# A change to a kernel

A Trainium2 kernel in Tile. Each change is traced through the code before it is run; then its result is given, and at the end why.

## The inputs

From the reference program:

~~~python
D_MODEL = 1024
BATCH = 1
SEQ = 1024
DEPTH = 1
EPS = 1e-6
POOL_WINDOWS = (2, 4, 8, 16)
N_POOL_GROUPS = len(POOL_WINDOWS)
POOL_WIDTH = D_MODEL // 2
POOL_GC = POOL_WIDTH // N_POOL_GROUPS
HEAD_DIM = 64
N_Q_HEADS = (D_MODEL // 2) // HEAD_DIM
N_KV_HEADS = 2
GROUP = N_Q_HEADS // N_KV_HEADS
ATTN_WIDTH = N_Q_HEADS * HEAD_DIM
KV_WIDTH = N_KV_HEADS * HEAD_DIM
WINDOW = 128
BLOCK = 128
NEG_INF = -1e30
ROPE_THETA = 500000.0
ROT_DIM = HEAD_DIM // 4
N_BRANCHES = 2
GATE_WIDTH = N_BRANCHES * D_MODEL
IN_SPLITS = (POOL_WIDTH, POOL_WIDTH + ATTN_WIDTH, POOL_WIDTH + ATTN_WIDTH + KV_WIDTH,
             POOL_WIDTH + ATTN_WIDTH + 2 * KV_WIDTH)
IN_WIDTH = POOL_WIDTH + ATTN_WIDTH + 2 * KV_WIDTH + GATE_WIDTH
D_FF = 4 * D_MODEL
kernel_name = "hybrid_pool_swa_sink_gated_block"
_drawn_inputs = setup_inputs
def setup_inputs(seed: int = 0) -> dict:
    key = jax.random.key(seed)
    ks = jax.random.split(key, 16)
    nrm = jax.random.normal
    f32 = jnp.float32
    def gain(k):
        return 1.0 + 0.1 * nrm(k, (DEPTH, D_MODEL), f32)
    return {
        "x": nrm(ks[0], (BATCH, SEQ, D_MODEL), f32),
        "g_mix_pre": gain(ks[1]),
        "w_in": nrm(ks[2], (DEPTH, D_MODEL, IN_WIDTH), f32) * D_MODEL ** -0.5,
        "b_in": 0.02 * nrm(ks[3], (DEPTH, IN_WIDTH), f32),
        "w_pool": nrm(ks[4], (DEPTH, N_POOL_GROUPS, POOL_GC, POOL_GC), f32) * POOL_GC ** -0.5,
        "pool_scale": 1.0 + 0.1 * nrm(ks[5], (DEPTH, POOL_WIDTH), f32),
        "attn_sinks": 0.5 * nrm(ks[6], (DEPTH, N_Q_HEADS), f32),
        "w_branch_pool": nrm(ks[7], (DEPTH, POOL_WIDTH, D_MODEL), f32) * POOL_WIDTH ** -0.5,
        "w_branch_attn": nrm(ks[8], (DEPTH, ATTN_WIDTH, D_MODEL), f32) * ATTN_WIDTH ** -0.5,
        "w_out": nrm(ks[9], (DEPTH, D_MODEL, D_MODEL), f32) * D_MODEL ** -0.5,
        "g_mix_post": gain(ks[10]),
        "g_mlp_pre": gain(ks[11]),
        "w_up": nrm(ks[12], (DEPTH, D_MODEL, D_FF), f32) * D_MODEL ** -0.5,
        "w_down": nrm(ks[13], (DEPTH, D_FF, D_MODEL), f32) * D_FF ** -0.5,
        "g_mlp_post": gain(ks[14]),
    }
def setup_inputs(seed=0):
    import zlib
    import numpy as np
    out = dict(_drawn_inputs(seed))
    spreads = {}
    factors = {'b_in': 3.3, 'attn_sinks': 8.0}
    for name, (base, spread) in spreads.items():
        noise = np.random.default_rng([zlib.crc32(name.encode()), seed]).standard_normal(out[name].shape)
        drawn = base * np.exp(spread * noise) if base else spread * noise
        out[name] = __import__('jax').numpy.asarray(drawn.astype(out[name].dtype))
    for name, factor in factors.items():
        out[name] = (out[name] * factor).astype(out[name].dtype)
    return out
~~~

## The kernel

This version passes the check below. Parts that the changes do not touch are left out, as marked.

~~~python
import numpy as np
from contextlib import ExitStack
import concourse.bass as bass
import concourse.tile as tile
from concourse import mybir
from concourse._compat import with_exitstack
F32 = mybir.dt.float32
F32R = mybir.dt.float32r
AF = mybir.ActivationFunctionType
ALU = mybir.AluOpType
AX = mybir.AxisListType
P = 128
S = 1024
D = 1024
NT = S // P
NK = D // P
EPS = 1e-6
NEG = -1e30
WINDOWS = (2, 4, 8, 16)
NH = 8
HD = 64
ROT = 16
THETA = 500000.0
F = 4096
NF = F // P
HEAD_ORDER = (0, 4, 1, 5, 2, 6, 3, 7)
SOFT_ORDER = (0, 1, 4, 5, 2, 3, 6, 7)
PASSES = ((0, 0), (0, 1), (1, 0))
C_ID = 0
C_MASK = C_ID + P
C_COS = C_MASK + 2 * P
C_SIN = C_COS + NT * 8
C_CNT = C_SIN + NT * 8
C_N = C_CNT + 16
V_G = 0
V_BU = V_G + 8
V_BG = V_BU + 4
V_PS = V_BG + 16
V_ONE = V_PS + 4
V_N = V_ONE + 1
@with_exitstack
def block_kernel(ctx: ExitStack, tc, xt, x, consts, vecs, sinks, b_qkv, g_post, g_mlp, g_mlp_post,
                 w_qkv, w_u, w_g, w_pool, w_bp, w_ba, w_o, w_up, w_dn, x1_dram, spill, f_dram, out):
    nc = tc.nc
    act, dve, pool, pe = nc.scalar, nc.vector, nc.gpsimd, nc.tensor
    cp = ctx.enter_context(tc.tile_pool(name="cp", bufs=1))
    bcp = ctx.enter_context(tc.tile_pool(name="bcp", bufs=2))
    st = ctx.enter_context(tc.tile_pool(name="st", bufs=3))
    wp = ctx.enter_context(tc.tile_pool(name="wp", bufs=6))
    sp = ctx.enter_context(tc.tile_pool(name="sp", bufs=3))
    psa_pool = tc.tile_pool(name="psa", bufs=1, space=bass.MemoryType.PSUM)
    psum = {"pool": psa_pool.__enter__(), "bufs": {"sc": 1, "at": 3, "mm": 3}}
    z_dram, y_dram, yp_dram = (spill[i:j] for i, j in ((0, 16), (16, 20), (20, 24)))
    cnt = [0]
    def nm(s):
        cnt[0] += 1
        return f"{s}_{cnt[0]}"
    def stage(shape):
        return st.tile([P] + shape, F32, tag="st", name=nm("st"))
    def wslot(shape):
        return wp.tile([P] + shape, F32R, tag="wh", name=nm("wh"))
    yp_pool = tc.tile_pool(name="yy", bufs=4, side="right")
    yy = yp_pool.__enter__()
    ga_ = ctx.enter_context(tc.tile_pool(name="ga", bufs=6))
    ap_pool = tc.tile_pool(name="ap", bufs=1)
    ap_ = ap_pool.__enter__()
    def at(tag, bufs, shape, dt=F32):
        return ap_.tile([P] + shape, dt, tag=tag, name=nm(tag), bufs=bufs)
    def bank(tag, shape=None):
        return psum["pool"].tile([P] + (shape or [512]), F32, tag=tag, name=nm(tag), bufs=psum["bufs"][tag])
    def small(n=8, tag="sm"):
        return sp.tile([P, n], F32, tag=tag, name=nm(tag))
    def flat(t):
        return t.rearrange("p a b -> p (a b)")
    def f32(ap):
        return ap.bitcast(F32)
    def split(hi, lo, src, eng=dve):
        act.copy(hi, src)
        eng.tensor_tensor(lo, src, f32(hi), ALU.subtract)
    def rsqrt(out_r, sums, n):
        s = small()
        act.activation(s[:, :n], sums, AF.Sqrt, scale=1.0 / D, bias=eps)
        ms = small()
        dve.tensor_scalar(ms[:, :n], sums, 1.0 / D, EPS, ALU.mult, ALU.add)
        r = small()
        dve.reciprocal(r[:, :n], s[:, :n])
        t = small()
        if n == 1:
            dve.scalar_tensor_tensor(t[:, :1], r[:, :1], r[:, :1], ms[:, :1], ALU.mult, ALU.mult)
        else:
            dve.tensor_tensor(t[:, :n], r[:, :n], r[:, :n], ALU.mult)
            dve.tensor_tensor(t[:, :n], t[:, :n], ms[:, :n], ALU.mult)
        dve.tensor_scalar(t[:, :n], t[:, :n], -0.5, 1.5, ALU.mult, ALU.add)
        dve.tensor_tensor(out_r, r[:, :n], t[:, :n], ALU.mult)
    ROOT_D = D ** -0.5
    def rsqrt_sum(out_r, a, b, n=1):
        s = small()
        ms = small()
        if n == 1:
            act.activation(s[:, :1], a, AF.Sqrt, bias=b)
            dve.tensor_tensor(ms[:, :1], a, b, ALU.add)
        else:
# ... lines 103 to 114 left out
    cst = cp.tile([P, C_N], F32, name="cst")
    vec = cp.tile([P, V_N], F32, name="vec")
    snk = cp.tile([P, NH], F32, name="snk")
    nsnk = cp.tile([P, NH], F32, name="nsnk")
    r1 = cp.tile([P, NT], F32, name="r1")
    eps = cp.tile([P, 1], F32, name="eps")
    dve.memset(eps, EPS)
    pad = sp.tile([P, 32], F32, name="pad", bufs=1)
    dve.memset(pad, 0.0)
    warm = small(1, "warm")
    act.activation(warm, eps, AF.Identity)
    ident = cst[:, C_ID:C_ID + P]
    from_prev = cst[:, C_MASK:C_MASK + P].bitcast(mybir.dt.uint32)
    own_t = cst[:, C_MASK + P:C_MASK + 2 * P]
    neg = cp.tile([P, 1], F32, name="neg")
    dve.memset(neg, NEG)
    def bcast(src, n):
        t = bcp.tile([P, 1024], F32, tag="bc", name=nm("bc"))
        nc.sync.dma_start(t[:, :n], src.unsqueeze(0).broadcast_to([P, n]))
        return t
    xpool = tc.tile_pool(name="xp", bufs=16, side="right", reuse_waits="tile")
    xp = xpool.__enter__()
    xs_ = []
    wq, wkv = [], []
    nc.sync.dma_start(vec, vecs)
    def mm_q(n, k, bq):
        for j, (xh, h) in enumerate(PASSES):
            pe.matmul(bq, xs_[k][n // 4][:, xh, n % 4 * P:(n % 4 + 1) * P], wq[k][:, h, :],
                      start=k == 0 and j == 0, stop=k == NK - 1 and j == 2)
    def mm_kv(n, k, joint=False):
        for j, (xh, h) in enumerate(PASSES):
            pe.matmul(bkv[n // 2 * 2][:, n % 2, :], xs_[k][n // 4][:, xh, n % 4 * P:(n % 4 + 1) * P],
                      wkv[k // 2][:, h, k % 2, :], start=k == 0 and j == 0 and not (joint and n % 2),
                      stop=k == NK - 1 and j == 2 and not (joint and n % 2 == 0))
    bq01 = bank("sc", [2, 512])
    bq = {0: bq01[:, 0, :], 1: bq01[:, 1, :], 2: bank("mm"), 3: bank("mm")}
    bkv = {0: bank("at", [2, 256]), 2: bank("at", [2, 256])}
    bss = bank("at", [NT])
    sq = at("qkv", 4, [S])
    ones = vec[:, V_ONE:V_ONE + 1]
    for k in range(NK):
        xs = at("s4", 4, [S])
        ws = stage([768])
        if k < 2:
            nc.sync.dma_start(xs[:, :512], xt[k][:, :512])
            nc.sync.dma_start(ws, w_qkv[k])
            nc.sync.dma_start(xs[:, 512:], xt[k][:, 512:])
        else:
            nc.sync.dma_start(xs, xt[k])
            nc.sync.dma_start(ws, w_qkv[k])
        halves_ = [xp.tile([P, 2, 512], F32R, tag="x", name=nm("x")) for _ in range(2)]
        gk = vec[:, V_G + k:V_G + k + 1]
        q = wslot([2, 512]) if k < 6 else ga_.tile([P, 2, 512], F32R, tag="ga", name=nm("wq"))
        if k % 2 == 0:
            wkv.append(ga_.tile([P, 2, 2, 256], F32R, tag="ga", name=nm("wkv")))
        kv = wkv[-1]
        for th, t in enumerate(halves_):
            c = slice(th * 512, (th + 1) * 512)
            act.activation(t[:, 0, :], xs[:, c], AF.Identity, scale=gk)
            dve.scalar_tensor_tensor(t[:, 1, :], xs[:, c], gk, f32(t[:, 0, :]), ALU.mult, ALU.subtract)
            if th == 0:
                split(q[:, 0, :], q[:, 1, :], ws[:, :512])
                split(kv[:, 0, k % 2, :], kv[:, 1, k % 2, :], ws[:, 512:])
        if k == 0:
            act.activation(sq, xs, AF.Square)
        else:
            act.activation(xs, xs, AF.Square)
            (pool if k < NK - 1 else dve).tensor_tensor(sq, sq, xs, ALU.add)
        xs_.append(halves_)
        wq.append(q)
        for n in range(4):
            mm_q(n, k, bq[n])
        for n in range(4):
            mm_kv(n, k, joint=True)
    nc.sync.dma_start(cst, consts)
    nc.sync.dma_start(snk, sinks.unsqueeze(0).broadcast_to([P, NH]))
    bq_b = bcast(b_qkv, 768)
    dve.tensor_scalar(nsnk, snk, -1.0, None, ALU.mult)
    for n in range(NT):
        pe.matmul(bss[:, n:n + 1], sq[:, n * P:(n + 1) * P], ones, start=n == 0, stop=n == NT - 1)
    rsqrt(r1, bss[:, :NT], NT)
    khi = at("khi", 1, [S], F32R)
    klo = at("klo", 1, [S], F32R)
    vs, dvs = {}, {}
    y = [[None, None], [None, None]]
    for th in range(2):
        for kh in range(2):
            y[th][kh] = yy.tile([P, 2, 512], F32, tag="y", name=nm("y"))
    qts = {}
    tfs = {}
    def pre_qkv(n):
        tf = y[1][n - 2].rearrange("p a b -> p (a b)") if n in (2, 3) else at("qkv", 4, [1024])
        tfs[n] = tf
        t = tf[:, :768].rearrange("p (h d) -> p h d", d=HD)
        rn = r1[:, n:n + 1]
        dve.scalar_tensor_tensor(tf[:, :512], bq[n], rn, bq_b[:, :512], ALU.mult, ALU.add)
        dve.scalar_tensor_tensor(tf[:, 512:768], bkv[n // 2 * 2][:, n % 2, :], rn, bq_b[:, 512:768], ALU.mult, ALU.add)
        c = cst[:, C_COS + 8 * n:C_COS + 8 * n + 8].unsqueeze(1).unsqueeze(1).broadcast_to([P, 10, 2, 8])
        s = cst[:, C_SIN + 8 * n:C_SIN + 8 * n + 8].unsqueeze(1).unsqueeze(1).broadcast_to([P, 10, 2, 8])
        rot = t[:, :10, :ROT].rearrange("p h (a b) -> p h a b", a=2)
        a = tf[:, 768:928].rearrange("p (h a b) -> p h a b", a=2, b=8)
        b = sp.tile([P, 10, 2, 8], F32, tag="rb", name=nm("rb"), bufs=1)
        eng = pool if n else dve
        eng.tensor_tensor(a, rot, c, ALU.mult)
        eng.tensor_tensor(b, rot, s, ALU.mult)
        eng.tensor_tensor(rot[:, :, 0, :], a[:, :, 0, :], b[:, :, 1, :], ALU.subtract)
        eng.tensor_tensor(rot[:, :, 1, :], a[:, :, 1, :], b[:, :, 0, :], ALU.add)
    def post_qkv(n):
        tf = tfs[n]
        t = tf[:, :768].rearrange("p (h d) -> p h d", d=HD)
        bt, bk = (bank("at" if n < 2 else "mm") for _ in range(2))
        for m in range(4):
            pe.transpose(bt[:, m * P:(m + 1) * P], tf[:, m * P:(m + 1) * P], ident)
        pe.transpose(bk[:, :P], tf[:, 512:640], ident)
        qt = at("qt", 2, [2, 512], F32R)
        split(qt[:, 0, :], qt[:, 1, :], bt)
        ks = slice(n * P, (n + 1) * P)
        split(khi[:, ks], klo[:, ks], bk[:, :P])
        vt = at("v", 4, [2, 3, HD], F32R)
        pool.memset(f32(vt[:, :, 1, :]), 0.0)
        split(vt[:, 0, ::2, :], vt[:, 1, ::2, :], t[:, 10:12, :], pool)
        vs[n] = vt.rearrange("p l a d -> p l (a d)")
        qts[n] = qt
        if n:
            dt_ = at("dv", 3, [2, 3, HD], F32R)
            dv = tf[:, 768:896].rearrange("p (a d) -> p a d", d=HD)
            pool.tensor_tensor(dv, t[:, 10:12, :], tfs.pop(n - 1)[:, 640:768].rearrange("p (a d) -> p a d", d=HD),
                               ALU.subtract)
            pool.memset(f32(dt_[:, :, 1, :]), 0.0)
            split(dt_[:, 0, ::2, :], dt_[:, 1, ::2, :], dv, pool)
            dvs[n] = dt_.rearrange("p l a d -> p l (a d)")
    scores, soft = {}, {}
    SCALE = HD ** -0.5
    def score(n, g):
        qt = qts[n]
        k0 = max(n - 1, 0) * P
        nk = 2 * P if n else P
        s4 = at("sc4", 4, [4, P])
        if g == 0:
            soft[n] = tuple(sp.tile([P, NH], F32, tag=t, name=nm(t)) for t in ("nmx", "es", "den"))
        nmx = soft[n][0]
        sb = bank("sc", [2, 2, 256])
        with tc.high_priority():
            for i in range(2):
                m = 2 * g + i
                for j, (qx, kx) in enumerate(((0, klo), (1, khi), (0, khi))):
                    for kv in range(2):
                        r = slice(kv * HD, (kv + 1) * HD)
                        pe.matmul(sb[:, kv, i, :nk], qt[r, qx, m * P:(m + 1) * P], kx[r, k0:k0 + nk],
                                  start=j == 0, stop=j == 2)
        heads = sb.rearrange("p a b k -> p (a b) k")
        act.copy(s4, heads[:, :, nk - P:nk])
        prev = heads[:, :, :P] if n else neg.unsqueeze(1).broadcast_to([P, 4, P])
        dve.copy_predicated(s4, from_prev.unsqueeze(1).broadcast_to([P, 4, P]), prev)
        gs = slice(4 * g, 4 * g + 4)
        dve.tensor_reduce(nmx[:, gs], s4, AX.X, ALU.max)
        dve.scalar_tensor_tensor(nmx[:, gs], nmx[:, gs], -SCALE, nsnk[:, gs], ALU.mult, ALU.min)
        scores[n, g] = s4
    probs = {}
    def attend_t(n, g):
        s4 = scores.pop((n, g))
        nmx, es, den = soft[n]
        gs = slice(4 * g, 4 * g + 4)
        dve.tensor_tensor(es[:, gs], snk[:, gs], nmx[:, gs], ALU.add)
        act.activation(es[:, gs], es[:, gs], AF.Exp)
        for j in range(4):
            h = 4 * g + j
            act.activation(s4[:, j], s4[:, j], AF.Exp, scale=SCALE, bias=nmx[:, h:h + 1], accum_out=den[:, h:h + 1])
        dve.tensor_tensor(den[:, gs], den[:, gs], es[:, gs], ALU.add)
        dve.reciprocal(den[:, gs], den[:, gs])
        dve.tensor_tensor(s4, s4, den[:, gs].unsqueeze(2).broadcast_to([P, 4, P]), ALU.mult)
        b = bank("at", [4, P])
        for j in range(4):
            pe.transpose(b[:, j], s4[:, j], ident)
        pt = at("s4", 4, [2, 4, P], F32R)
        split(pt[:, 0], pt[:, 1], b)
        pc = None
        if n:
            pc = at("s4", 4, [2, 4, P], F32R)
            for h in range(2):
                pool.tensor_tensor(pc[:, h], f32(pt[:, h]), own_t.unsqueeze(1).broadcast_to([P, 4, P]), ALU.mult)
        probs[n, g] = pt, pc
    def attend_v(n, g):
        pt, pc = probs.pop((n, g))
        yb = bank("at", [2, P])
        parts = ((vs[n - 1], pt), (dvs[n], pc)) if n else ((vs[0], pt),)
        mms = [(v, p, kv, j) for v, p in parts for kv in range(2) for j in PASSES]
        mms.sort(key=lambda e: (e[1] is pc, e[3][1]))
        for j, (v, p, kv, (vh, ph)) in enumerate(mms):
            pe.matmul(yb.rearrange("p m q -> p (m q)"), v[:, vh, kv * HD:kv * HD + P],
                      p[:, ph, 2 * kv:2 * kv + 2].rearrange("p i q -> p (i q)"), start=j == 0, stop=j == len(mms) - 1)
        c = (n % 4) * P
        act.copy(y[n // 4][g][:, :, c:c + P], yb)
    def attend(n, g):
        attend_t(n, g)
        attend_v(n, g)
    def qkv_tile(n):
        bq[n] = bank("mm")
        if n % 2 == 0:
            bkv[n] = bank("mm", [2, 256])
        for k in range(NK):
            mm_q(n, k, bq[n])
        for k in range(NK):
            mm_kv(n, k)
    rb = bcp.tile([P, 1024], F32, tag="bc", name="rb_all")
    def make_rb():
        for th in range(2):
            b = bank("at")
            for i in range(4):
                n = 4 * th + i
                pe.matmul(b[:, i * P:(i + 1) * P], r1[:, n:n + 1].broadcast_to([P, P]), ident,
                          start=True, stop=True)
            act.copy(rb[:, th * 512:(th + 1) * 512], b)
    def load_w(src, shape):
        ws = stage(shape)
        nc.sync.dma_start(ws, src)
        hi, lo = wslot(shape), wslot(shape)
        split(hi, lo, ws)
        return hi, lo
    def mm_fm(bs, whi, wlo, rhs, nk):
        for k in range(nk):
            for th in range(2):
                for hl in range(2):
                    pe.matmul(bs[th], whi[:, k, :], rhs(k, hl, th), start=k == 0 and hl == 0, stop=False)
            for th in range(2):
                pe.matmul(bs[th], wlo[:, k, :], rhs(k, 0, th), start=False, stop=k == nk - 1)
    def xr(k, hl, th):
        return xs_[k][th][:, hl, :]
    OPERAND = {1: "B11", 2: "B21", 3: "B22", 4: "T4", 5: "T1", 6: "T2", 7: "T3"}
    class Pairs:
        def __init__(self, src, big, result, close_first, close0, close1):
            self.src, self.big, self.result = src, big, result
            self.close_first, self.close0, self.close1 = close_first, close0, close1
            self.X = {n: [None] * 4 for n in OPERAND.values()}
            self.raw, self.w, self.sums, self.f0, self.b1 = {}, {}, {}, {}, {}
        def load(self, f, t=None):
            t = stage([NK, P]) if t is None else t
            nc.sync.dma_start(t, self.src[f])
            self.raw[f] = t
        def operand(self, p, i):
            r0, r1_ = self.raw[2 * p], self.raw.get(2 * p + 1)
            if i in (5, 6, 3):
                if p not in self.sums:
                    self.sums[p] = ga_.tile([P, 2, 4, P], F32, tag="ga", name=nm("ws"))
# ... lines 359 to 369 left out
            else:
                src = r0[:, :4] if i == 1 else r0[:, 4:] if i == 2 else r1_[:, 4:]
            t = self.big([2, 4, P]) if i in (5, 6, 7) and p else wslot([2, 4, P])
            split(t[:, 0], t[:, 1], src)
            self.w[p, i] = t
        def prepare(self, p):
            self.load(2 * p)
            self.operand(p, 1)
            self.operand(p, 2)
        def mm(self, b, p, i, kts=range(4), after=False):
            w, xo = self.w[p, i], self.X[OPERAND[i]]
            for kt in kts:
                for j, (wh, xh) in enumerate(PASSES):
                    pe.matmul(b, w[:, wh, kt, :], xo[kt][:, xh, :], start=not after and kt == 0 and j == 0,
                              stop=kt == 3 and j == 2, skip_group_check=after)
        def m1(self, p, b, f=None):
            self.b1[p] = b
            self.mm(b, p, 1)
            self.f0[p] = self.result() if f is None else f
            act.copy(self.f0[p][:, 512:], b)
        def m2(self, p):
            b = self.b1.pop(p)
            self.mm(b, p, 2, after=True)
            self.close_first(self.f0[p][:, :512], b)
        def rest(self, p, f1, b6, b7, b5, done=(), then=None, b4=None):
            f0 = self.f0.pop(p)
            u2 = f0[:, 512:]
            if 6 not in done:
                self.mm(b6, p, 6)
            dve.tensor_tensor(u2, u2, b6, ALU.add)
            if p in self.b1:
                self.f0[p] = f0
                self.m2(p)
            if 7 not in done:
                self.mm(b7, p, 7)
            v7 = f1[:, 512:] if b4 is None else f1[:, :512]
            dve.tensor_tensor(v7, u2, b7, ALU.add)
            if then:
                then()
            self.mm(b5, p, 5)
            dve.tensor_tensor(f1[:, 512:], v7, b5, ALU.add)
            if b4 is None:
                self.mm(b7, p, 4, after=True)
                dve.tensor_tensor(f1[:, :512], u2, b7, ALU.add)
            else:
                self.mm(b4, p, 4)
                dve.tensor_tensor(v7, v7, b4, ALU.add)
            self.close1(2 * p + 1, f1)
            self.mm(b5, p, 3, after=True)
            dve.tensor_tensor(u2, u2, b5, ALU.add)
            self.close0(2 * p, f0)
    pre_qkv(0)
    pre_qkv(1)
    post_qkv(0)
    score(0, 0)
    score(0, 1)
    post_qkv(1)
    pre_qkv(2)
    pre_qkv(3)
    for n in range(NT):
        if n + 4 < NT:
            qkv_tile(n + 4)
        if n:
            score(n, 1)
        attend(n, 0)
        if n + 1 < NT:
            score(n + 1, 0)
        attend(n, 1)
        if n % 4 == 3:
            for kh in range(2):
                nc.sync.dma_start(y_dram[n // 4 * 2 + kh], flat(y[n // 4][kh]))
        if n == 1:
            make_rb()
        if n + 2 < NT:
            post_qkv(n + 2)
        if n + 4 < NT:
            pre_qkv(n + 4)
    us = {}
    def pool_u(gi):
        whi, wlo = load_w(w_u[gi], [NK, P])
        u = ga_.tile([P, S], F32, tag="ga", name=nm("u"))
        for th in range(2):
            sl = slice(th * 512, (th + 1) * 512)
            b = bank("mm")
            for k in range(NK):
                for j, (xh, h) in enumerate(PASSES):
                    pe.matmul(b, (whi, wlo)[h][:, k, :], xr(k, xh, th), start=k == 0 and j == 0,
                              stop=k == NK - 1 and j == 2)
            dve.tensor_tensor(u[:, sl], b, rb[:, sl], ALU.mult)
        act.activation(u, u, AF.Identity, bias=vec[:, V_BU + gi:V_BU + gi + 1])
        us[gi] = u
    def ar(shape):
        return ga_.tile([P] + shape, F32R, tag="ga", name=nm("ar"))
    wps = stage([4, P])
    nc.sync.dma_start(wps, w_pool)
    wpt = ar([2, 4, P])
    split(wpt[:, 0], wpt[:, 1], wps)
    d = {}
    def pool_in(gi):
        w = WINDOWS[gi]
        u = us[gi]
        src, step = u, 1
        while step < w:
            t = flat(yy.tile([P, 2, 512], F32, tag="y", name=nm("t")))
            dve.tensor_tensor(t[:, step:], src[:, step:], src[:, :S - step], ALU.add)
            dve.tensor_copy(t[:, :step], src[:, :step])
            src, step = t, 2 * step
        dve.scalar_tensor_tensor(u[:, w - 1:], src[:, w - 1:], 1.0 / w, u[:, w - 1:], ALU.mult, ALU.subtract)
        dve.tensor_tensor(src[:, :w - 1], src[:, :w - 1], cst[:, C_CNT:C_CNT + w - 1], ALU.mult)
        dve.tensor_tensor(u[:, :w - 1], src[:, :w - 1], u[:, :w - 1], ALU.subtract)
        dhi, dlo = ar([S]), ar([S])
        split(dhi, dlo, u)
        d[gi] = dhi, dlo
    def pool_mix(gi):
        dhi, dlo = d.pop(gi)
        yt = us.pop(gi)
        for th in range(2):
            sl = slice(th * 512, (th + 1) * 512)
            b = bank("at")
            pe.matmul(b, wpt[:, 0, gi, :], dhi[:, sl], start=True, stop=False)
            pe.matmul(b, wpt[:, 0, gi, :], dlo[:, sl], start=False, stop=False)
            pe.matmul(b, wpt[:, 1, gi, :], dhi[:, sl], start=False, stop=True)
            act.activation(yt[:, sl], b, AF.Identity, scale=vec[:, V_PS + gi:V_PS + gi + 1])
        nc.scalar.dma_start(yp_dram[gi], yt)
    pool_u(3)
    pool_in(3)
    pool_u(2)
    pool_u(1)
    pool_mix(3)
    pool_in(2)
    pool_u(0)
    pool_mix(2)
    pool_in(1)
    pool_in(0)
    ap_pool.__exit__(None, None, None)
    psa_pool.__exit__(None, None, None)
    psum["pool"] = ctx.enter_context(tc.tile_pool(name="ps", bufs=4, space=bass.MemoryType.PSUM,
                                                reuse_waits="tile"))
    psum["bufs"] = {"at": 4, "mm": 4}
    gp_pool = tc.tile_pool(name="gp", bufs=17, reuse_waits="tile")
    gp = gp_pool.__enter__()
    def g32(shape):
        return gp.tile([P] + shape, F32, tag="g", name=nm("g"))
    def gr(shape):
        return gp.tile([P] + shape, F32R, tag="g", name=nm("gr"))
    def gate_first(f, b):
        dve.tensor_tensor(f, b, rb[:, :512], ALU.mult)
    def gate_close(m, f):
        act.activation(f, f, AF.Sigmoid, bias=vec[:, V_BG + m:V_BG + m + 1])
        nc.scalar.dma_start(z_dram[m], f)
    def gate_close0(m, f):
        dve.tensor_tensor(f[:, 512:], f[:, 512:], rb[:, 512:], ALU.mult)
        gate_close(m, f)
    def gate_close1(m, f):
        dve.tensor_tensor(f, f, rb, ALU.mult)
        gate_close(m, f)
    def gate_result():
        return flat(yy.tile([P, 2, 512], F32, tag="y", name=nm("z")))
    gt = Pairs(w_g, ar, gate_result, gate_first, gate_close0, gate_close1)
    for kt in range(4):
        for n, (k, th) in (("B11", (kt, 0)), ("B21", (4 + kt, 0)), ("B22", (4 + kt, 1))):
            gt.X[n][kt] = xs_[k][th]
    def build_gate(kt):
        ab = []
        for k in (kt, 4 + kt):
            t = g32([S]) if kt < 3 else ga_.tile([P, S], F32, tag="ga", name=nm("xr"))
            nc.sync.dma_start(t, xt[k])
            ab.append(t)
        act.activation(ab[0], ab[0], AF.Identity, scale=vec[:, V_G + kt:V_G + kt + 1])
        gb = vec[:, V_G + 4 + kt:V_G + 5 + kt]
        a0, a1, b0, b1 = (t[:, th * 512:(th + 1) * 512] for t in ab for th in range(2))
        dve.tensor_tensor(a0, a1, a0, ALU.subtract)
# ... lines 542 to 544 left out
        for name, src in (("T2", b1), ("T1", a0), ("T3", a1), ("T4", b0)):
            if kt == 3:
                t = xp.tile([P, 2, 512], F32R, tag="x", name=nm(name))
# ... lines 548 to 554 left out
    build_gate(0)
    gt.m1(0, bank("mm"))
    gt.m1(1, bank("mm"))
    build_gate(1)
    pool_mix(1)
# ... lines 560 to 563 left out
    gt.prepare(3)
    gt.m1(2, bank("mm"))
    gt.m2(2)
    build_gate(3)
    gt.prepare(4)
    for p in (3, 4):
        gt.m1(p, bank("mm"), g32([S]))
        gt.m2(p)
    asp = [[None, None], [None, None]]
    def load_attn():
        for kh in range(2):
            for th in range(2):
                ws = stage([2, 512])
                nc.sync.dma_start(flat(ws), y_dram[2 * th + kh])
                hi = xp.tile([P, 2, 512], F32R, tag="x", name=nm("yahi"))
                lo = xp.tile([P, 2, 512], F32R, tag="x", name=nm("yalo"))
                split(hi, lo, ws)
                asp[th][kh] = (hi, lo)
    NG0 = 5
    for p in range(8):
        gt.load(2 * p)
        gt.load(2 * p + 1, g32([NK, P]) if p > 2 else None)
        for i in (6, 7, 5, 4, 3) if p < NG0 else (1, 6, 2, 7, 5, 4, 3):
            gt.operand(p, i)
        tag = "at" if p % 2 == 0 else "mm"
        if p >= NG0:
            gt.m1(p, bank(tag))
        gt.rest(p, gate_result(), bank(tag), bank(tag), bank(tag), then=load_attn if p == 7 else None)
    def gate_load(m):
        t = g32([S])
        nc.sync.dma_start(t, z_dram[m])
        return t
    def branch(w, rhs, z):
        whi, wlo = load_w(w, [4, P])
        bs = [bank("mm"), bank("mm")]
        mm_fm(bs, whi, wlo, rhs, 4)
        for th in range(2):
            sl = slice(th * 512, (th + 1) * 512)
            dve.tensor_tensor(z[:, sl], z[:, sl], bs[th], ALU.mult)
        return z
    za = [branch(w_ba[m], lambda k, hl, th: asp[th][k // 2][hl][:, k % 2, :], gate_load(8 + m)) for m in range(8)]
    ysp = []
    for kt in range(4):
        ws = stage([S])
        nc.sync.dma_start(ws, yp_dram[kt])
        hi = xp.tile([P, S], F32R, tag="x", name=nm("yphi"))
        lo = xp.tile([P, S], F32R, tag="x", name=nm("yplo"))
# ... lines 611 to 613 left out
    def merge(m, zp):
        mt = []
        for th in range(2):
            sl = slice(th * 512, (th + 1) * 512)
            (pool if m < 6 else dve).tensor_tensor(zp[:, sl], zp[:, sl], za[m][:, sl], ALU.add)
            t = ar([2, 512]) if th == 1 and 1 <= m <= 6 else gr([2, 512])
            split(t[:, 0, :], t[:, 1, :], zp[:, sl])
            mt.append(t)
        mg.append(mt)
    wos = []
    def load_wo(k, tile_):
        s_ = stage([D])
        nc.sync.dma_start(s_, w_o[k])
        hi, lo = tile_("wohi"), tile_("wolo")
        split(hi, lo, s_)
        wos.append((hi, lo))
    def wo_early(name):
        return yy.tile([P, D], F32R, tag="y", name=nm(name))
    for m in range(8):
# ... lines 633 to 635 left out
        if m < 7:
            merge(m, zp)
    xpool.__exit__(None, None, None)
    xqpool = tc.tile_pool(name="xq", bufs=4, side="right", reuse_waits="tile")
    xq = xqpool.__enter__()
    opool = tc.tile_pool(name="wo", bufs=12, side="right", reuse_waits="tile")
    wo = opool.__enter__()
    for k in range(2, NK):
# ... lines 644 to 647 left out
        load_wo(k, lambda name: wo.tile([P, D], F32R, tag="wo", name=nm(name)))
    def mean_sq(src_halves, junk_halves):
        a = small(2, "sq")
        for i in range(2):
            act.activation(junk_halves[i], src_halves[i], AF.Square, scale=ROOT_D, accum_out=a[:, i:i + 1])
        b = small()[:, :1]
        dve.tensor_scalar(b, a[:, 0:1], EPS, None, ALU.add)
        r = small(1, "rr")
        rsqrt_sum(r, a[:, 1:2], b)
        return r
    def halves(t):
        return t[:, :512], t[:, 512:]
    hs = [None] * NT
    obs = {}
    def out_mm(n, ks):
        th, i = n // 4, n % 4
        if n not in obs:
            tag = "at" if n in (0,) else "mm"
            obs[n] = bank(tag), bank(tag)
        for k in ks:
            for hl in range(2):
                l = mg[k][th][:, hl, i * P:(i + 1) * P]
                for whl in range(2 - hl):
                    for dj in range(2):
                        pe.matmul(obs[n][dj], l, wos[k][whl][:, dj * 512:(dj + 1) * 512],
                                  start=k == 0 and hl == 0 and whl == 0, stop=k == NK - 1 and hl == 1)
    def out_post(n):
        bs = obs.pop(n)
        xs = stage([D])
        nc.sync.dma_start(xs, x[n])
        t = xq.tile([P, D], F32, tag="x1", name=nm("x1"))
        r = mean_sq(bs, halves(t))
        for dj in range(2):
            sl = slice(dj * 512, (dj + 1) * 512)
            dve.scalar_tensor_tensor(t[:, sl], bs[dj], r, gpost_b[:, sl], ALU.mult, ALU.mult)
        dve.tensor_tensor(t, t, xs, ALU.add)
        nc.sync.dma_start(x1_dram[n], t)
        hs[n] = t, xs
    def out_norm(n):
        t, xs = hs[n]
        r = mean_sq(halves(t), halves(xs))
        dve.scalar_tensor_tensor(t, t, r, gmlp_b, ALU.mult, ALU.mult)
        hs[n] = t
    raw = [None] * 4
    def tr_block(th, k):
        b = bank("at", [4, P])
        for i in range(4):
            pe.transpose(b[:, i, :], hs[4 * th + i][:, k * P:(k + 1) * P], ident)
        return flat(b)
    def build_first():
        for kt in range(4):
            raw[kt] = g32([2, 512])
            for h, name in ((0, "B11"), (1, "B21")):
                b = tr_block(0, 4 * h + kt)
                t = gr([2, 512])
                split(t[:, 0, :], t[:, 1, :], b)
                act.copy(raw[kt][:, h, :], b)
                X[name][kt] = t
    def build_second(kt):
# ... lines 707 to 709 left out
        else:
            tmp = ga_.tile([P, 2, 512], F32, tag="ga", name=nm("tt"))
# ... lines 712 to 718 left out
        for name, src in (("T2", t2), ("T1", r11), ("T3", t3), ("B22", b22), ("T4", r21)):
            if name == "B22":
                t = ar([2, 512])
            else:
                t = (yy.tile([P, 2, 512], F32R, tag="y", name=nm(name)) if kt == 0 else
                     fp.tile([P, 2, 512], F32R, tag="T", name=nm(name)))
            split(t[:, 0, :], t[:, 1, :], src)
            X[name][kt] = t
    def up_close_first(f, b):
        act.activation(f, b, AF.Relu)
    f_odd = {}
    def up_close0(m, f):
        act.activation(f[:, 512:], f[:, 512:], AF.Relu)
        act.activation(f, f, AF.Square)
        def store():
            g = f_odd.pop(m + 1)
            t = g32([2, 512])
            s4 = bcp.tile([P, 1024], F32, tag="bc", name=nm("s4"))[:, :512]
# ... lines 737 to 740 left out
            fd = f_dram[m // 2]
            q = nc.sync if m < NF - 2 else nc.scalar
            q.dma_start(fd[:, 4:6, :], t)
            q.dma_start(fd[:, 0:2, :], f.rearrange("p (a b) -> p a b", b=512))
# ... lines 745 to 747 left out
    def flush():
        while stores:
            stores.pop()()
    def up_close1(m, f):
        act.activation(f, f, AF.Relu)
        act.activation(f, f, AF.Square)
        f_odd[m] = f
        nc.scalar.dma_start(f_dram[m // 2][:, 2:4, :], f.rearrange("p (a b) -> p a b", b=512))
    def up_big(shape):
        return xq.tile([P] + shape, F32R, tag="x1", name=nm("wx"))
    up = Pairs(w_up, up_big, lambda: g32([S]), up_close_first, up_close0, up_close1)
    X = up.X
    for ks in (range(NK - 1), range(NK - 1, NK)):
        out_mm(0, ks)
        out_mm(1, ks)
# ... lines 763 to 765 left out
    out_norm(1)
    for n in range(2, NT):
        if n == 5:
            out_mm(n, range(0))
            build_first()
            out_mm(n, range(0, NK))
        else:
            out_mm(n, range(NK))
        out_post(n)
        out_norm(n)
        if n == 5:
            for p in range(3):
                up.prepare(p)
    opool.__exit__(None, None, None)
    fpool = tc.tile_pool(name="fp", bufs=12, side="right", reuse_waits="tile")
    fp = fpool.__enter__()
    gfin_b = bcast(g_mlp_post, D)
    NP = NF // 2
    NF0 = 5
    A_OF = {1: 0, 7: 1, 2: 2, 4: 3, 5: 4, 6: 5, 3: 6}
    B_OF = {"B11": (0, 0), "B12": (0, 1), "B21": (1, 0), "B22": (1, 1)}
    NS = NF // 4
# ... lines 788 to 790 left out
    def f_block(c, s_):
        return f_rows[s_, c]
    def w_block(name, s_):
        h, dj = B_OF[name]
        return w_rows[s_, h][:, :, dj * 512:(dj + 1) * 512]
    up.prepare(3)
    up.prepare(4)
    up.load(0)
    up.load(1)
    for p in range(4):
        up.m1(p, bank("mm"))
    def first_kt(kt):
        up.mm(b6, 0, 6, (kt,))
        up.mm(b7, 0, 7, (kt,))
    build_second(0)
    up.m2(0)
    up.m1(4, bank("mm"))
    build_second(1)
    up.operand(0, 6)
    up.m2(1)
    b6, b7 = bank("at"), bank("at")
    build_second(2)
    for i in (7, 5, 4, 3):
# ... lines 814 to 822 left out
    def load_pair(p):
        up.load(2 * p)
        up.load(2 * p + 1, g32([NK, P]))
    load_pair(1)
    up.rest(0, ga_.tile([P, S], F32, tag="ga", name="f1_first"), b6, b7, bank("at"), done=(6, 7),
            b4=bank("mm"))
    for p in range(1, NP):
        first = p < NF0
        for i in (6, 7, 5, 4, 3) if first else (1, 6, 2, 7, 5, 4, 3):
            up.operand(p, i)
        tag = "at" if p % 2 == 0 else "mm"
        if p == NP - 1:
            for s_, (ft, wt) in ((0, (stage([2, 512]), stage([2, 512]))), (1, (stage([2, 512]), g32([2, 512]))),
# ... lines 836 to 855 left out
    rpool = tc.tile_pool(name="rp", bufs=24, side="right", reuse_waits="tile")
    rp = rpool.__enter__()
    dl = ctx.enter_context(tc.tile_pool(name="dl", bufs=16, reuse_waits="tile"))
    def acc4(name):
        return [dl.tile([P, 512], F32, tag="acc", name=nm(name), bufs=16) for _ in range(4)]
    def raw_tile():
        return dl.tile([P, 2, 512], F32, tag="raw", name=nm("raw"), bufs=4)
    sq = sp.tile([P, 2, NT], F32, tag="fsq", name="fsq", bufs=1)
    rr = sp.tile([P, NT], F32, tag="frr", name="frr", bufs=1)
    junk = dl.tile([P, 512], F32, tag="junk", name="junk", bufs=1)
    res, xf = {}, {}
    def resident(name, s_):
        t = rp.tile([P, 2, 512], F32, tag="w", name=nm(name))
        nc.sync.dma_start(t, w_block(name, s_))
        res[name, s_] = t
    def streamed(name, s_):
        t = raw_tile()
        nc.sync.dma_start(t, w_block(name, s_))
        return t
# ... lines 875 to 908 left out
    def down_mm(i, s_, bs, after, order):
        for s2, k2, t in order:
            fo, wo_ = opers[i, s2]
            for j, (fh, wh) in enumerate(PASSES):
                pe.matmul(bs[t], fo[fh][:, k2, t * P:(t + 1) * P], wo_[wh][:, k2, :],
                          start=not after and s2 == 0 and k2 == 0 and j == 0,
                          stop=s2 == NS - 1 and k2 == 1 and j == 2, skip_group_check=after)
    def fin_sq(n, dj, v):
        act.activation(junk, v, AF.Square, scale=ROOT_D, accum_out=sq[:, dj, n:n + 1])
    def fin_gain(dj, o, v):
        dve.tensor_tensor(o, v, gfin_b[:, dj * 512:(dj + 1) * 512], ALU.mult)
    def fin_half(n, dj, v):
        fin_sq(n, dj, v)
        fin_gain(dj, v, v)
    def load_x1(n):
        t = rp.tile([P, 2, 512], F32, tag="w", name=nm("xf"))
        nc.sync.dma_start(flat(t), x1_dram[n])
        xf[n] = t
    def add_eps(ns, dj):
        dve.tensor_scalar(sq[:, dj, ns], sq[:, dj, ns], EPS, None, ALU.add)
    def fin_out(n, hv):
        if n not in xf:
            t = stage([2, 512])
            nc.sync.dma_start(flat(t), x1_dram[n])
            xf[n] = t
        for dj in (1, 0):
            o = xf[n][:, dj, :]
            dve.scalar_tensor_tensor(o, hv[dj][n % 4], rr[:, n:n + 1], o, ALU.mult, ALU.add)
            (nc.scalar if dj and n == NT - 1 else nc.sync).dma_start(out[n][:, dj * 512:(dj + 1) * 512], o)
    PRODUCTS = (1, 5, 2, 3, 6, 7, 4)
    LATE = 3
# ... lines 940 to 942 left out
    AHEAD = 2
# ... lines 944 to 1002 left out
    bq = b_in[512:1024].reshape(NH, HD)[list(HEAD_ORDER)].reshape(512)
    def fm(w, nm_):
        kk = w.shape[0] // P
        return c(w.reshape(kk, P, nm_, P).transpose(2, 1, 0, 3))
# ... lines 1007 to 1043 left out
def kernel(**inputs):
# ... lines 1045 to 1048 left out
    for name, arr in _layout(inputs):
        arrays[f"in_{name}_dram"] = np.ascontiguousarray(arr)
        args.append(nc.dram_tensor(f"in_{name}_dram", arr.shape, F32, kind="ExternalInput").ap())
    x1 = nc.dram_tensor("x1_dram", (NT, P, D), F32, kind="Internal").ap()
    spill = nc.dram_tensor("spill_dram", (24, P, S), F32, kind="Internal").ap()
    fd = nc.dram_tensor("f_dram", (NF // 2, P, 7, 512), F32, kind="Internal").ap()
    out = nc.dram_tensor("out_0_dram", (NT, P, D), F32, kind="ExternalOutput").ap()
# ... lines 1056 to 1060 left out
~~~

## The check

Each version is built for the chip and then run in the instruction-level simulator with its race detector on. The run must end, and the outputs must be finite and agree with the reference within bounds. A version can fail by a data race, a semaphore race, a deadlock, NaN or inf, wrong values, a read of memory that it has not written, or a refusal by the build. The simulator fills memory that was never written with NaN and refuses most reads of bytes that still belong to an earlier tile. Tile gives a tile its slot at its first write; tiles of one tag take their slots in the order in which the code first writes them, while other ready work may be reordered; a deadlock over slots is found when the kernel is built.

## Change 1, to the kernel above

~~~diff
--- before.py
+++ after.py
@@ -193,6 +193,7 @@
     for n in range(NT):
         pe.matmul(bss[:, n:n + 1], sq[:, n * P:(n + 1) * P], ones, start=n == 0, stop=n == NT - 1)
     rsqrt(r1, bss[:, :NT], NT)
+    act.activation(warm, r1[:, :1], AF.Exp)
     khi = at("khi", 1, [S], F32R)
     klo = at("klo", 1, [S], F32R)
     vs, dvs = {}, {}
@@ -222,7 +223,7 @@
     def post_qkv(n):
         tf = tfs[n]
         t = tf[:, :768].rearrange("p (h d) -> p h d", d=HD)
-        bt, bk = (bank("at" if n < 2 else "mm") for _ in range(2))
+        bt, bk = bank("at"), bank("at")
         for m in range(4):
             pe.transpose(bt[:, m * P:(m + 1) * P], tf[:, m * P:(m + 1) * P], ident)
         pe.transpose(bk[:, :P], tf[:, 512:640], ident)
@@ -254,14 +255,13 @@
             soft[n] = tuple(sp.tile([P, NH], F32, tag=t, name=nm(t)) for t in ("nmx", "es", "den"))
         nmx = soft[n][0]
         sb = bank("sc", [2, 2, 256])
-        with tc.high_priority():
-            for i in range(2):
-                m = 2 * g + i
-                for j, (qx, kx) in enumerate(((0, klo), (1, khi), (0, khi))):
-                    for kv in range(2):
-                        r = slice(kv * HD, (kv + 1) * HD)
-                        pe.matmul(sb[:, kv, i, :nk], qt[r, qx, m * P:(m + 1) * P], kx[r, k0:k0 + nk],
-                                  start=j == 0, stop=j == 2)
+        for i in range(2):
+            m = 2 * g + i
+            for j, (qx, kx) in enumerate(((0, klo), (1, khi), (0, khi))):
+                for kv in range(2):
+                    r = slice(kv * HD, (kv + 1) * HD)
+                    pe.matmul(sb[:, kv, i, :nk], qt[r, qx, m * P:(m + 1) * P], kx[r, k0:k0 + nk],
+                              start=j == 0, stop=j == 2)
         heads = sb.rearrange("p a b k -> p (a b) k")
         act.copy(s4, heads[:, :, nk - P:nk])
         prev = heads[:, :, :P] if n else neg.unsqueeze(1).broadcast_to([P, 4, P])
@@ -292,7 +292,7 @@
         if n:
             pc = at("s4", 4, [2, 4, P], F32R)
             for h in range(2):
-                pool.tensor_tensor(pc[:, h], f32(pt[:, h]), own_t.unsqueeze(1).broadcast_to([P, 4, P]), ALU.mult)
+                dve.tensor_tensor(pc[:, h], f32(pt[:, h]), own_t.unsqueeze(1).broadcast_to([P, 4, P]), ALU.mult)
         probs[n, g] = pt, pc
     def attend_v(n, g):
         pt, pc = probs.pop((n, g))
@@ -305,25 +305,13 @@
                       p[:, ph, 2 * kv:2 * kv + 2].rearrange("p i q -> p (i q)"), start=j == 0, stop=j == len(mms) - 1)
         c = (n % 4) * P
         act.copy(y[n // 4][g][:, :, c:c + P], yb)
-    def attend(n, g):
-        attend_t(n, g)
-        attend_v(n, g)
-    def qkv_tile(n):
-        bq[n] = bank("mm")
-        if n % 2 == 0:
-            bkv[n] = bank("mm", [2, 256])
-        for k in range(NK):
-            mm_q(n, k, bq[n])
-        for k in range(NK):
-            mm_kv(n, k)
     rb = bcp.tile([P, 1024], F32, tag="bc", name="rb_all")
     def make_rb():
         for th in range(2):
             b = bank("at")
             for i in range(4):
                 n = 4 * th + i
-                pe.matmul(b[:, i * P:(i + 1) * P], r1[:, n:n + 1].broadcast_to([P, P]), ident,
-                          start=True, stop=True)
+                pe.transpose(b[:, i * P:(i + 1) * P], r1[:, n:n + 1].broadcast_to([P, P]), ident)
             act.copy(rb[:, th * 512:(th + 1) * 512], b)
     def load_w(src, shape):
         ws = stage(shape)
@@ -418,51 +406,81 @@
             self.mm(b5, p, 3, after=True)
             dve.tensor_tensor(u2, u2, b5, ALU.add)
             self.close0(2 * p, f0)
-    pre_qkv(0)
-    pre_qkv(1)
-    post_qkv(0)
-    score(0, 0)
-    score(0, 1)
-    post_qkv(1)
-    pre_qkv(2)
-    pre_qkv(3)
-    for n in range(NT):
-        if n + 4 < NT:
-            qkv_tile(n + 4)
-        if n:
-            score(n, 1)
-        attend(n, 0)
-        if n + 1 < NT:
-            score(n + 1, 0)
-        attend(n, 1)
-        if n % 4 == 3:
-            for kh in range(2):
-                nc.sync.dma_start(y_dram[n // 4 * 2 + kh], flat(y[n // 4][kh]))
-        if n == 1:
-            make_rb()
-        if n + 2 < NT:
-            post_qkv(n + 2)
-        if n + 4 < NT:
-            pre_qkv(n + 4)
-    us = {}
-    def pool_u(gi):
-        whi, wlo = load_w(w_u[gi], [NK, P])
-        u = ga_.tile([P, S], F32, tag="ga", name=nm("u"))
-        for th in range(2):
-            sl = slice(th * 512, (th + 1) * 512)
-            b = bank("mm")
-            for k in range(NK):
-                for j, (xh, h) in enumerate(PASSES):
-                    pe.matmul(b, (whi, wlo)[h][:, k, :], xr(k, xh, th), start=k == 0 and j == 0,
-                              stop=k == NK - 1 and j == 2)
-            dve.tensor_tensor(u[:, sl], b, rb[:, sl], ALU.mult)
-        act.activation(u, u, AF.Identity, bias=vec[:, V_BU + gi:V_BU + gi + 1])
-        us[gi] = u
+    us, wu = {}, {}
     def ar(shape):
         return ga_.tile([P] + shape, F32R, tag="ga", name=nm("ar"))
+    def others():
+        for n in range(4, NT):
+            bq[n] = bank("mm")
+            for k in range(NK):
+                mm_q(n, k, bq[n])
+                yield 3 * 0.227
+            if n == NT - 1:
+                wu[3] = load_w(w_u[3], [NK, P])
+            if n % 2 == 0:
+                bkv[n] = bank("mm", [2, 256])
+            for k in range(NK):
+                mm_kv(n, k)
+                yield 3 * 0.12
+            pre_qkv(n)
+        for gi in (3, 2, 1, 0):
+            if gi:
+                wu[gi - 1] = load_w(w_u[gi - 1], [NK, P])
+            whi, wlo = wu.pop(gi)
+            u = ga_.tile([P, S], F32, tag="ga", name=nm("u"))
+            for th in range(2):
+                sl = slice(th * 512, (th + 1) * 512)
+                b = bank("mm")
+                for k in range(NK):
+                    for j, (xh, h) in enumerate(PASSES):
+                        pe.matmul(b, (whi, wlo)[h][:, k, :], xr(k, xh, th), start=k == 0 and j == 0,
+                                  stop=k == NK - 1 and j == 2)
+                    yield 3 * 0.227
+                dve.tensor_tensor(u[:, sl], b, rb[:, sl], ALU.mult)
+            act.activation(u, u, AF.Identity, bias=vec[:, V_BU + gi:V_BU + gi + 1])
+            us[gi] = u
+    stream = others()
+    owed = [0.0]
+    def fill(t):
+        owed[0] += t
+        while owed[0] > 0:
+            c = next(stream, None)
+            if c is None:
+                owed[0] = 0.0
+                return
+            owed[0] -= c
+    half_steps = [(n, g) for n in range(NT) for g in range(2)]
+    with tc.manual_schedule(engines={mybir.EngineType.PE}):
+        pre_qkv(0)
+        pre_qkv(1)
+        pre_qkv(2)
+        pre_qkv(3)
+        fill(5.4)
+        make_rb()
+        post_qkv(0)
+        score(0, 0)
+        fill(1.5)
+        post_qkv(1)
+        score(0, 1)
+        fill(3.0)
+        score(1, 0)
+        fill(3.0)
+        for i, (n, g) in enumerate(half_steps):
+            attend_t(n, g)
+            fill(1.8)
+            if i + 3 < len(half_steps):
+                score(*half_steps[i + 3])
+            if g == 0 and n + 2 < NT:
+                post_qkv(n + 2)
+            fill(2.4)
+            attend_v(n, g)
+            if n % 4 == 3 and g == 1:
+                for kh in range(2):
+                    nc.sync.dma_start(y_dram[n // 4 * 2 + kh], flat(y[n // 4][kh]))
+        fill(1e3)
     wps = stage([4, P])
     nc.sync.dma_start(wps, w_pool)
-    wpt = ar([2, 4, P])
+    wpt = bcp.tile([P, 2, 4, P], F32R, tag="bc", name="wpt")
     split(wpt[:, 0], wpt[:, 1], wps)
     d = {}
     def pool_in(gi):
@@ -491,13 +509,9 @@
             pe.matmul(b, wpt[:, 1, gi, :], dhi[:, sl], start=False, stop=True)
             act.activation(yt[:, sl], b, AF.Identity, scale=vec[:, V_PS + gi:V_PS + gi + 1])
         nc.scalar.dma_start(yp_dram[gi], yt)
-    pool_u(3)
     pool_in(3)
-    pool_u(2)
-    pool_u(1)
     pool_mix(3)
     pool_in(2)
-    pool_u(0)
     pool_mix(2)
     pool_in(1)
     pool_in(0)
~~~

### Trace

1. Hunks in diff order:
- A new `act.activation(warm, r1[:, :1], AF.Exp)` follows `rsqrt`.
- `post_qkv` takes `bt` and `bk` always from PSUM tag `at` (3 bufs).
- `score` loses `tc.high_priority()`.
- The `pc` product moves from `pool` to `dve`.
- `attend` and `qkv_tile` go, and `make_rb` uses `pe.transpose`.
- The main loop becomes a generator `others()` fed by `fill`, inside `tc.manual_schedule` for PE, with scores three half-steps ahead. This touches tags `qt`, `v`, `dv`, `sc4`, `s4`, `nmx/es/den`, `qkv`, `mm`, `at`, `wh`, `ga` and `st`.
- `pool_u` folds into the generator.
- `wpt` moves from `ga` to `bc` (2 bufs).
- The `pool_u` calls are removed.

2. The `warm` activation. `warm` is [P,1], was written once and is never read. `r1` is written by the last DVE op of `rsqrt`, and Tile puts the semaphore between DVE and ACT. r1 is near 1 for normal x, so Exp is finite. This closes at once.

3. `make_rb`. `out = in.T @ identity` with `in[p,j] = r1[p]` gives `out[i,j] = r1[j]`, the same value as the old matmul. Input and output are both F32, as the Trainium skill's PSUM page requires for transposes (input dtype, uncast). Four transposes share one bank at disjoint columns, and nothing accumulates. `ident` comes from `cst`, loaded earlier in the code.

4. `pc` on `dve`. Both inputs are in SBUF and start at partition 0, so no quadrant mismatch arises. The output tile is F32R, as before. Legal.

5. Are generator tiles traced before their readers? One tile costs 8·0.681 + 8·0.36 = 8.33. Cumulative ends: n=4 8.33, n=5 16.66, n=6 24.98, n=7 33.3; four u tiles at 10.9 bring 76.9. Fills before the loop sum to 12.9, and each half-step adds 4.2. `post_qkv(4)` is traced at i=4 after 12.9+16.8+1.8 = 31.5, past 8.33. `post_qkv(5)` comes at 39.9 against 16.66, `post_qkv(6)` at 48.3 against 24.98, `post_qkv(7)` at 56.7 against 33.3. `fill(1e3)` drains the rest, so `us` is complete before `pool_in(3)`. `rb` is traced by `make_rb` before any u multiply.

6. Tag `qkv`, 4 bufs: sq, tf0, tf1, tf4, then tf5 in sq's slot, tf6 in tf0's, tf7 in tf1's. Could tf6 wait on something PE has yet to reach? `pre_qkv(6)` is traced when cost passes 24.98, in i=2's `fill(2.4)` (23.1 to 25.5). The last readers of tf0 are `post_qkv(0)`'s transposes and `post_qkv(1)`'s `dv` subtract, both traced before the loop. tf7 arrives in i=4 (31.5 to 33.9), while tf1's last reader is `post_qkv(2)` at i=0. No cycle.

7. Tag `mm`, 3 bufs: bq2, bq3, bq4 fill it. bkv4 and bq5 need `pre_qkv(2)` and `(3)`, traced before `fill(5.4)`. bq6 needs `pre_qkv(4)`; bkv6 and bq7 need `pre_qkv(5)`; both precede them in the generator. The u banks need `pre_qkv(6)`/`(7)`, settled in step 6. A partial group may stay open while other PE work runs, but that work writes other banks, so no `first_mm` clears its bits. In bkv[4] the n=5 start comes after n=4's group has stopped; bits are cleared, data is kept.

8. Tag `at`: bkv0, bkv2 and bss are live at first. `make_rb` needs bss (released by `rsqrt`) and one bkv (released by `pre_qkv`). In a middle half-step PE writes `b`, then `bt`/`bk`, then `yb`. `b` is released by the split into `pt`, whose `s4` slot was held by operands of `attend_v(i-2)`. `bt` is released by the split into `qt`. `yb` is released by the copy to `y`. Each release rests on earlier PE work only, provided the `qt` count holds.

9. `qt`, 2 bufs. `post_qkv(2)` at i=0 wants qt0, last read by `score(0,1)` before the loop. `post_qkv(3)` at i=2 wants qt1, last read by `score(1,1)` at i=0. In general `score(n+1,1)` precedes `post_qkv(n+2)`, whose slot was qt[n], last read by `score(n,1)`. At i=2n+1, `score(n+2,0)` finds `post_qkv(n+2)` already traced. Last trips: `post_qkv(7)` at n=5, `score(7,1)` at i=12. Holds.

10. `v`, 4 bufs: during `post_qkv(n+2)` v[n-1] to v[n+2] are live, exactly 4; v[n-2] ended with `attend_v(n-1,1)`. `dv`, 3 bufs: dv[n] to dv[n+2], exactly 3. `sc4`, 4 bufs: i to i+3, with i-1 released by its transposes. `nmx`, 3 bufs: `score(n+2,0)` is the third live one, while `soft[n-1]` ended in `attend_t(n-1,1)`. `s4`: a pair live and a pair being freed. All fit.

11. `sc`, 1 buf of two banks. Each score waits for the previous ACT copy and, where the previous score is of a tile with n > 0, its predicated copy, neither of which depends on later PE work. Row halves kv=0 and kv=1 write separate banks (512 floats each), so the two row tiles do not meet in one bank. The first score waits for `pre_qkv(0)` and `(1)`.

12. Does `y[1]` get overwritten early? tf2 and tf3 live there. tf2's last reader is `post_qkv(3)` at i=2, and tf3's is `post_qkv(4)` at i=4. `attend_v(4,0)` writes at i=8. y[0] and y[1] are stored at n=3 and n=7, after their last copy; `pool_in(3)` reuses these slots afterwards with Tile's waits.

13. `wh`, 6 bufs: wq0 to wq5 are last read by `mm_q(7,k)`, and `load_w(w_u[3])` stands after that loop. w_u[2] and w_u[1] take the other four; w_u[0] needs w_u[3]'s pair, read by gi=3's matmuls, traced before. `ga`, 6 bufs: wkv and wq6/7 end with tile 7; then u3 to u0 plus d3 make 6. After mixes 3 and 2, u1, u0, d1 and d0 make 6, where the old code wanted 7 with `wpt`. Looser than before.

14. `wpt` in `bc`: size 2·4·128·4 = 4096 bytes, equal to the tag's tile. Order is bq_b, rb_all, wpt. wpt takes bq_b's slot, last read by `pre_qkv(7)`, already traced. Could it hold up a later `bc` tile? The bcasts of `gpost_b`/`gmlp_b` and `pool_mix(0)` fall in left-out lines; the printed users of those gains are in the output phase, well after the pool mixes, so nothing printed closes a cycle.

15. Removing `high_priority` changes only timing; fixing PE order also makes a PE instruction that waits for a slot hold up the PE work written after it, which the steps above traced; Tile still emits the semaphores. Values are unchanged except for exact data movement in `rb`. The riskiest new accesses are the full `v`/`dv`/`sc4` rotations under fixed PE order, closed by `attend_v(n, g)` of the earlier tile standing before `post_qkv(n+2)` and by `score(*half_steps[i + 3])` following `attend_t(n, g)`. No fault was found; the forecast is that the build finds a schedule and the outputs agree.

Verdict before the run: it passes the check (chance of passing: 87 in 100).

### Result

The version passed the check.

## Why change 1 passed

A near version deadlocked:

~~~text
DeadlockException: Deadlock detected!
Tile bc_598_3979 (needed by I-3980, InstDMACopy from kernel.py::133) is waiting for a slot of tag 'bc' of pool 'bcp' (bufs=2); all of that tag's slots are held by bc_597_3977, rb_all_470.
Tile ar_274_2012 (needed by I-2014, InstTensorTensor from kernel.py::79) is waiting for a slot of tag 'ga' of pool 'ga' (bufs=6); all of that tag's slots are held by ar_268_1993, ar_273_2011, u_161_1151, u_196_1394, u_226_1618, u_251_1818.
[cut]
~~~

From that version to this one:

~~~diff
--- before.py
+++ after.py
@@ -481,5 +481,5 @@
     wps = stage([4, P])
     nc.sync.dma_start(wps, w_pool)
-    wpt = ar([2, 4, P])
+    wpt = bcp.tile([P, 2, 4, P], F32R, tag="bc", name="wpt")
     split(wpt[:, 0], wpt[:, 1], wps)
     d = {}
~~~

The most fragile place is tag `ga` (6 bufs) at `pool_in(3)`. `others()` is traced to its end before `pool_in(3)`, so all four `u` tiles are live before `dhi, dlo = ar([S]), ar([S])`: 4 + 2 = 6, exactly full. `wpt = bcp.tile([P, 2, 4, P], F32R, tag="bc", name="wpt")` keeps the weight out of that count.

The near version had `wpt = ar([2, 4, P])`, making 7. Its message lists four `u_` tiles, ar_268_1993 (likely `wpt`) and ar_273_2011 (likely `dhi`), with ar_274_2012 (likely `dlo`) waiting. `dlo` must be written before `pool_mix(3)` can free anything, and `wpt` is needed by every mix, so the cycle closes. The bc_598_3979 wait is likely downstream: `rb_all` is still owed to gate work.

The kernel before the change kept `wpt` in `ga` safely because `pool_in(3)` ran after only `pool_u(3)`: 1 + 1 + 2 = 4. Its later demand of 7 at `pool_in(0)` could wait for `pool_mix(1)`, whose operands were already held.

In `bc`, `wpt` is 4096 bytes, the tag's size, and follows `bq_b`, last read by `pre_qkv(7)`. The deciding rule, slots held until the last reader, comes from the code and the message.

On a chip. No chip run of this version is shown, and a pass in the simulator leaves that open.

The trace in hindsight. The forecast was right. Step 13 decided it, with "u3 to u0 plus d3 make 6", and step 14 closed the move to `bc`. One phrase in step 13 is false: "Looser than before". That holds at `pool_in(0)` (6 against 7), but at `pool_in(3)` demand rose from 4 to 6 of 6, and that is where the near version died. The step never put `wpt` back into that moment. Step 5 is also wrong that `fill(1e3)` drains the rest: by its own costs the fills reach 12.9 + 15·4.2 + 1.8 = 77.7 in the last half-step, past 76.9, so `others()` is already exhausted and `fill(1e3)` finds nothing; the conclusion that `us` is complete stands. The other recounted figures stand, among them 12.9, 31.5 and 4096. Step 14 rested partly on left-out lines for the later `bc` tiles and for `pool_mix(0)`; the pass settles that doubt for the build and the simulator.

To carry over. When producers are hoisted so that all their tiles are live before the first consumer, count the tag at that first consumer with every long-lived tile included, and ask whether the tile that would wait is itself needed to free a slot.
